# A change to a kernel

A Trainium2 kernel in raw Bass. Each change is traced through the code before it is run; then its result is given, and at the end why.

## The inputs

From the reference program:

~~~python
D_MODEL = 1024
BATCH = 1
SEQ = 256
DEPTH = 2
N_META = 16
LEAD = 128
PAD = LEAD - N_META
Q_BLOCK = 128
CHUNK = 64
EPS = 1e-6
NEG_INF = -1e30
MLA_HEADS = 8
MLA_Q_LORA = 256
MLA_KV_LORA = 128
MLA_NOPE = 64
MLA_ROPE = 32
MLA_V = 64
MLA_QK = MLA_NOPE + MLA_ROPE
MLA_VW = MLA_HEADS * MLA_V
ROPE_THETA = 10000.0
GLA_HEADS = 4
GLA_DK = 64
GLA_DV = 128
GLA_KW = GLA_HEADS * GLA_DK
GLA_VW = GLA_HEADS * GLA_DV
GLA_GATE_RANK = 16
GLA_GATE_NORM = 16.0
HGRN_HEADS = 4
HGRN_DK = 128
HGRN_DV = 128
HGRN_KW = HGRN_HEADS * HGRN_DK
HGRN_VW = HGRN_HEADS * HGRN_DV
N_BRANCH = 3
IN_SPLITS = (MLA_Q_LORA, MLA_KV_LORA, MLA_ROPE, GLA_KW, GLA_KW, GLA_VW, GLA_GATE_RANK, GLA_VW, HGRN_KW, HGRN_KW, HGRN_VW, HGRN_VW, N_BRANCH * D_MODEL)
IN_COLS = sum(IN_SPLITS)
D_FF = 2816
N_EXPERTS = 8
TOP_K = 2
D_EXPERT = 3584
MOE_BLOCK = 128
N_DENSE = (DEPTH + 1) // 2
N_MOE = DEPTH // 2
kernel_name = 'hybrid_mla_gla_hgrn2_moe_block'
~~~

The reference program's inputs, by name, type and shape:

~~~text
x: float32 [1, 256, 1024]
meta_tokens: float32 [16, 1024]
attn_norm: float32 [2, 1024]
w_in: float32 [2, 1024, 7088]
mla_cq_norm: float32 [2, 256]
w_mla_uq: float32 [2, 256, 768]
mla_ckv_norm: float32 [2, 128]
w_mla_ukv: float32 [2, 128, 1024]
mla_q_norm: float32 [2, 96]
mla_k_norm: float32 [2, 96]
w_gla_g2: float32 [2, 16, 256]
b_gla_g: float32 [2, 256]
gla_o_norm: float32 [2, 128]
hgrn_lower_bounds: float32 [2, 512]
hgrn_o_norm: float32 [2, 128]
w_mla_o: float32 [2, 512, 1024]
w_gla_o: float32 [2, 512, 1024]
w_hgrn_o: float32 [2, 512, 1024]
w_out: float32 [2, 1024, 1024]
ffn_norm: float32 [2, 1024]
w_ff_gate: float32 [1, 1024, 2816]
w_ff_up: float32 [1, 1024, 2816]
w_ff_down: float32 [1, 2816, 1024]
w_router: float32 [1, 1024, 8]
b_router: float32 [1, 8]
w_exp_gate: float32 [1, 8, 1024, 3584]
w_exp_up: float32 [1, 8, 1024, 3584]
w_exp_down: float32 [1, 8, 3584, 1024]
~~~

## The kernel

This version passes the check below. Parts that the changes do not touch are left out, as marked.

~~~python
from contextlib import ExitStack
import concourse.bass as bass
import numpy as np
from concourse import mybir
F32, F32R, I32 = mybir.dt.float32, mybir.dt.float32r, mybir.dt.int32
ALU = mybir.AluOpType
ACT = mybir.ActivationFunctionType
AX = mybir.AxisListType
P = 128
D = 1024
KD = D // P
META = 16
SEQ = 256
T = META + SEQ
DEPTH = 2
EPS = 1e-6
NEG = -1e30
GUARD = 40.0
HEADS, NOPE, ROPE, VDIM = 8, 64, 32, 64
QK = NOPE + ROPE
CH = 64
NCH = 5
LP = NCH * CH
OFF = CH - META
GLA_DK = 64
FF = 2816
NF = FF // P
NE = 8
DE = 3584
SWAP = np.roll(np.arange(ROPE), ROPE // 2)
COL = dict(dq=0, dkv=256, kr=384, gq=416, gk=672, gv=928, gd=1440, r=1456,
           hq=1968, hf=2480, hi=2992, hg=3504, gate=4016)
BLOCKS = ((0, META), (META, P), (META + P, P))
RAW, HI, LOOK, LOOK_LO = 6, 4, 3, 2
MRAW = 14
ROWS = 32
N_T = 3
CAP = ROWS * N_T
NQ = P // ROWS
MAX_ITEMS = 13
PAIR_W = 2 * NQ
DQ = D // NQ
STRIPS = ((0, 1024), (1024, 1024), (2048, 1024), (3072, 512))
WIDE = STRIPS[:-1]
BOTH = 2
HALF_P = P // 2
N_DN = DE // P // 2
def expert_order():
    order, ends = [], []
    for s in range(len(WIDE)):
        for which in range(2):
            order += [(s, which, kt) for kt in range(0, KD, 2)]
            ends.append(len(order) - 1)
    order += [(len(WIDE), BOTH, kt) for kt in range(0, KD, 2)]
    ends += [len(order) - 1] * 2
    return order, ends[0::2], ends[1::2]
GATE_UP, GATE_END, UP_END = expert_order()
GU = len(GATE_UP)
ITEM = GU + N_DN
TURN_AT = 36
def h_block(f):
    s = min(f // 8, len(WIDE))
    return s, f - 8 * s
def turned_at(s, t, j):
    return STRIPS[s][0] * N_T // NQ + (t * (4 if s == len(WIDE) else 8) + j) * ROWS
def hidden_row(b):
    s, j = h_block(b)
    if s < len(WIDE):
        q, f = divmod(np.arange(P), ROWS)
        return STRIPS[s][0] + DQ * q + ROWS * j + f
    back, p = divmod(np.arange(P), HALF_P)
    q, f = divmod(p, ROWS)
    return STRIPS[s][0] + DQ * q + P * (1 - back) + ROWS * j + f
PCOL = {}
def param_columns():
    at = 0
    for name, n in (("attn", 8), ("ffn", 8), ("cq", 2), ("ckv", 1), ("qn", 1), ("kn", 1), ("bg", 2),
                    ("glao", 1), ("hgrno", 1), ("lb", 4)):
        PCOL[name] = at
        at += n
    return at
NPAR = param_columns()
def chunk_cols(c):
    if c == 0:
        return slice(OFF, CH), slice(0, META)
    return slice(c * CH, (c + 1) * CH), slice(META + (c - 1) * CH, META + c * CH)
def live(layer, kind):
    return slice(META if layer == DEPTH - 1 and kind in ("gate", "r", "hg", "wo", "wout") else 0, T)
def asks(layer):
    return META if layer == DEPTH - 1 else 0
def layer_jobs(layer):
    def run(kind, *which):
        return [(kind, i) for i in which]
# ... lines 94 to 103 left out
def ff_jobs(layer):
    jobs = []
    for f in range(NF):
        jobs += [("fg", f), ("fu", f)]
    jobs += [("fd", 3 * m + j) for m in range(8) for j in range(3)]
    return [(layer, k, i) for k, i in jobs]
def tile_shape(kind, i):
    if kind == "wo":
        return 4, 256
    if kind == "fd":
        return min(8, NF - 8 * (i % 3)), P
    return KD, P
# ... lines 116 to 142 left out
def mla_steps(layer):
    out = [("ss", 0), ("vm", 0)]
    for h in range(0, HEADS, 2):
        for s in ("qk", "nrm", "sc", "rc", "pt"):
            out += [(s, h), (s, h + 1)]
        out += [("pv", h + 1)]
    return [(layer, s, i) for s, i in out + [("ot", t) for t in range(4)]]
# ... lines 150 to 157 left out
    late = vt + 3 + (unit == 0)
# ... lines 159 to 165 left out
LATE = dict(ss=(0, 1), vm=(1, 0), qk=(0, 1), nrm=(0, 1), sc=(2, 1), rc=(1, 0), pt=(1, 1), pv=(0, 1),
# ... lines 167 to 195 left out
        for engine, late in zip(shares, (0, *LATE.get(s[1], (0, 0)))):
            shares[engine].setdefault(slot + late, []).append(s)
    return jobs, shares
def bass_hybrid_trunk(nc, A, out):
    jobs, shares = build_schedule()
    NG = len(jobs)
# ... lines 202 to 213 left out
    def J(layer, kind, i):
        return of_job[place[(layer, kind, i)]]
    def takes(part, s):
        return s[1] in part and (s[1] != "kt" or part is PE_PART or (part is ACT_PART) == (s[0] % 3 == 1))
    PE_PART = {"ss", "vm", "qk", "nrm", "sc", "pt", "pv", "gz", "vt", "kt", "ds", "a", "o", "n"}
    ACT_PART = {"ss", "vm", "qk", "nrm", "sc", "rc", "pt", "ot", "gz", "pre", "scan", "mul1", "mul2", "vt", "kt",
                "o"}
    DVE_PART = {"ss", "qk", "ks", "nrm", "sc", "rc", "pt", "pv", "ot", "gz", "scan", "mul1", "mul2", "mul3", "kt",
# ... lines 222 to 224 left out
    MLA_NAMES = {"ss", "vm", "qk", "ks", "nrm", "sc", "rc", "pt", "pv", "ot"}
    for e, (engine, have) in enumerate(zip(shares, (PE_PART, ACT_PART, DVE_PART))):
# ... lines 227 to 231 left out
    def N(where, name, i, engine):
        return number[(where, name, i)][("pe", "act", "dve").index(engine)]
    ORDER = {1: 0, 2: 1, 0: 2}
    def mixed_by(layer, b, m):
        return 16 * layer + 8 * (ORDER[b] - 1) + m + 1
    def heads_of(unit):
        return 4 if unit % 3 == 0 else 2
    with ExitStack() as ctx:
        def sb(name, shape, dt=F32, c=ctx):
            return c.enter_context(nc.sbuf_tensor(name, shape, dt))
        def sem(name):
            return ctx.enter_context(nc.semaphore(name))
        bank = [ctx.enter_context(nc.psum_tensor(f"bank{i}", [P, 512], F32)) for i in range(8)]
# ... lines 245 to 247 left out
        C = sb("C", [P, A["consts"].shape[1]])
# ... lines 249 to 255 left out
        def gate_of(b, m):
            return (O[:, m // 4, m % 4, :], mixed[:, m, :], gt[:, m, :])[b]
# ... lines 258 to 270 left out
        UH = sb("UH", [P, KD, T], F32R, mix)
        UL = sb("UL", [P, KD, T], F32R, mix)
        ez = sb("ez", [P, 2, T], c=mix)
        tok = ExitStack()
        OH = sb("OH", [P, 4, T], F32R, tok)
        OL = sb("OL", [P, 4, T], F32R, tok)
        Q, K, G, B, X, QE, KE = (sb(n, [P, 2, LP], c=tok) for n in ("Q", "K", "G", "B", "X", "QE", "KE"))
# ... lines 278 to 280 left out
        VT = sb("VT", [P, 4, T], c=tok)
        V = sb("V", [P, 2, 512], c=tok)
        V0 = sb("V0", [META, 512], c=tok)
        KLT = sb("KLT", [P, 4, 256], c=tok)
        S = sb("S", [P, 4, 4, P], c=tok)
        AT = sb("AT", [P, 2, T], c=tok)
        AT_RT = sb("AT_RT", [P, 2, T], c=tok)
# ... lines 288 to 290 left out
        O = sb("O", [P, 2, 4, T], c=tok)
# ... lines 292 to 308 left out
        OT = sb("OT", [P, 4, T], c=tok)
        tok.close()
        dense = ExitStack()
        HH = sb("HH", [P, NF, T], F32R, dense)
        HL = sb("HL", [P, NF, T], F32R, dense)
        XH = sb("XH", [P, KD, T], F32R, dense)
        XL = sb("XL", [P, KD, T], F32R, dense)
        dense.close()
        mix.close()
        turned_hs = sb("turned_hs", [P, DE * CAP // P])
        xt = sb("xt", [P, N_T, KD, ROWS])
        utok = sb("utok", [P, 2, D])
        acc = sb("acc", [P, 2, D])
        sg = sb("sg", [P, N_T * DQ])
        hs = sb("hs", [P, N_T * DQ])
        ysb = sb("ysb", [P, N_T, DQ])
        y_last = sb("y_last", [P, N_T, DQ])
        xtok = sb("xtok", [P, D])
        sel = sb("sel", [P, 2, P])
        rt = sb("rt", [P, 14, 2, NE])
        slot, top = sb("slot", [P, 2, 2]), sb("top", [P, 2, 4])
        row_r, slot_min = sb("row_r", [P, 2]), sb("slot_min", [P, 2])
        slot_row = sb("slot_row", [P, 2, 2], I32)
        iit = sb("iit", [1, 16 * NE])
        item_f = sb("item_f", [1, 16])
        it_i = sb("it_i", [1, 16], I32)
        nit_i = sb("nit_i", [1, 2], I32)
        pairs = sb("pairs", [P, 2 * N_T, 2])
        u_strips = sb("u_strips", [P, 2, NQ, KD, ROWS])
        late = sb("late", [P, 2924])
        chunk = [sb(f"chunk{i}", [P, 2048]) for i in range(MRAW)]
        MC = sb("MC", [P, P * 3])
        pair = sb("pair", [P, 2, 2, PAIR_W])
        iota, tri, least = MC[:, 0:P], MC[:, P:2 * P], MC[:, 2 * P:2 * P + NE]
        rows = pairs[:].bitcast(I32)
        xg = xtok[:, 0:N_T * DQ].rearrange("p (t c) -> p t c", t=N_T)
        slots = nc.dram_tensor("slots", ((MAX_ITEMS + 1) * CAP, PAIR_W), F32, kind="Internal").ap()
        u_rows = nc.dram_tensor("u_rows", (3 * P * NQ, DQ), F32, kind="Internal").ap()
        u_whole_rows = u_rows.rearrange("(r q) c -> r (q c)", q=NQ)
        ysum = acc[:].rearrange("p b d -> p (b d)")[:, 0:N_T * DQ].rearrange("p (t c) -> p t c", t=N_T)
        y_rows = nc.dram_tensor("y_rows", (3 * P * NQ, DQ), F32, kind="Internal").ap()
        y_whole = y_rows.rearrange("(r q) c -> r (q c)", q=NQ)
        landed = [sem(f"landed{i}") for i in range(RAW)]
        x_landed = [sem(f"x_landed{i}") for i in range(KD // 2)]
        zero_made, pair_added = sem("zero_made"), sem("pair_added")
        ones_landed, const_landed, par_landed, small_landed = (
            sem("ones_landed"), sem("const_landed"), sem("par_landed"), sem("small_landed"))
        small_used = sem("small_used")
        zeroed, sq_added = sem("zeroed"), sem("sq_added")
# ... lines 358 to 377 left out
        chosen, ranked, items_ready = sem("chosen"), sem("ranked"), sem("items_ready")
        sel_ready, slots_set, pair_landed = sem("sel_ready"), sem("slots_set"), sem("pair_landed")
        slot_row_made, w_made, slots_filled = sem("slot_row_made"), sem("w_made"), sem("slots_filled")
        pairs_loaded, this_made, rows_landed = sem("pairs_loaded"), sem("this_made"), sem("rows_landed")
        u_stored, h_stored, y_added, rows_added = sem("u_stored"), sem("h_stored"), sem("y_added"), sem("rows_added")
        row_step = sem("row_step")
        x_gathered, x_front, x_back = sem("x_gathered"), sem("x_front"), sem("x_back")
        chunk_done, sg_made, h_made, h_turned = sem("chunk_done"), sem("sg_made"), sem("h_made"), sem("h_turned")
        y_made = sem("y_made")
        y_gathered = sem("y_gathered")
        out_stored, rows_stored, last_made = sem("out_stored"), sem("rows_stored"), sem("last_made")
        class Steps:
            def __init__(self, eng, s):
                self.eng, self.s, self.n = eng, s, 0
            def __call__(self, ins):
                ins.then_inc(self.s, 1)
                self.n += 1
            def wait(self):
                self.eng.wait_ge(self.s, self.n)
        def drained(eng, o):
            eng.wait_ge(bank_free[o % 2], o // 2 + 1)
        def tile_source(layer, kind, i):
            r, c = tile_shape(kind, i)
            return A["w_dense"][place[(layer, kind, i)], :, 0:r * c].rearrange("p (r c) -> p r c", r=r), (r, c)
        def expert_chunk(e, k):
            return A["w_exp"][bass.ds(e, 1), k, :, :].rearrange("o p c -> (o p) c")
# ... lines 404 to 415 left out
        def squares_of_act(phase, m):
            return KD * phase - KD // 2 + m + 1 if phase else m // 2 + 1
# ... lines 418 to 423 left out
        def _(sp):
            for n in range(KD // 2):
                sp.dma_start(hT[:, 2 * n:2 * n + 2, :], A["tokens"][:, 2 * n:2 * n + 2, :]).then_inc(x_landed[n], 16)
            sp.dma_start(par[:], A["params"]).then_inc(par_landed, 16)
            for g, (layer, kind, i) in enumerate(jobs):
                if g == 2:
                    sp.dma_start(C[:, 2 * P:], A["consts"][:, 2 * P:]).then_inc(const_landed, 16)
                if layer == DEPTH - 1 and kind == "r" and i == 0:
                    sp.dma_start(wr[:], A["w_router"][0].rearrange("(k p) e -> p k e", p=P)).then_inc(router_landed, 16)
                    sp.dma_start(brb[:], A["b_router"][0:1, :].broadcast_to([P, NE])).then_inc(router_landed, 16)
                if kind == "gk" and i == 0:
                    if layer:
                        drained(sp, J(layer, "dq", 0)["out"] - 1)
                        drained(sp, J(layer, "dq", 0)["out"] - 2)
                    sp.dma_start(wuq[:], A["w_uq"][layer]).then_inc(small_landed, 16)
                    sp.dma_start(wukv[:], A["w_ukv"][layer]).then_inc(small_landed, 16)
                    sp.dma_start(wg2[:], A["w_gla_g2"][layer]).then_inc(small_landed, 16)
                if g >= RAW:
                    sp.wait_ge(stream_done, of_job[g - RAW]["part"] + of_job[g - RAW]["parts"])
                src, (r, c) = tile_source(layer, kind, i)
                sp.dma_start(raw[g % RAW][:, 0:r * c].rearrange("p (r c) -> p r c", r=r), src).then_inc(landed[g % RAW], 16)
            last_wo = J(DEPTH - 1, "wo", 3)
            sp.wait_ge(stream_done, last_wo["part"] + last_wo["parts"])
            sp.wait_ge(mix_done, 16 * DEPTH)
            sp.dma_start(MC[:], A["moe_consts"]).then_inc(moe_const, 16)
            sp.dma_start(pair[:].rearrange("p b n t -> p (b n t)"), A["pair_rows"]).then_inc(pair_landed, 16)
            def load_chunk(e, k):
                sp.dma_start(chunk[k % MRAW][:], expert_chunk(e, k)).then_inc(mlanded[k % MRAW], 16)
            for k in range(MRAW):
                load_chunk(0, k)
            sp.dma_start(slots.rearrange("(p r) t -> p (r t)", p=ROWS), A["slot_rows"]).then_inc(slots_set, 16)
            sp.wait_ge(zeroed, 2)
            sp.dma_start(u_whole_rows[SEQ:SEQ + P, :], xtok[:]).then_inc(u_stored, 16)
            sp.dma_start(y_whole[SEQ:SEQ + P, :], xtok[:]).then_inc(h_stored, 16)
            sp.wait_ge(acc_loaded, 4)
            sp.dma_start(y_whole[0:SEQ, :].rearrange("(b p) d -> p b d", p=P), acc[:]).then_inc(h_stored, 16)
            sp.wait_ge(u_split, 2)
            sp.dma_start(u_whole_rows[0:SEQ, :].rearrange("(b p) d -> p b d", p=P),
                         u_strips[:].rearrange("p b q k f -> p b (q k f)")).then_inc(u_stored, 16)
            sp.wait_ge(items_ready, 2)
            n_items = sp.value_load(nit_i[0:1, 0:1], min_val=1, max_val=MAX_ITEMS)
            n_before = sp.value_load(nit_i[0:1, 1:2], min_val=0, max_val=MAX_ITEMS - 1)
            with nc.Fori(0, n_before, engines=bass.OrderedEngineSet([sp.engine]), hint_back_edge=True) as i:
                e = sp.value_load(it_i[0:1, bass.ds(i, 1)], min_val=0, max_val=NE - 1)
                for k in range(MRAW, ITEM):
                    sp.wait_ge(chunk_done, i * ITEM + (k - MRAW + 1))
                    load_chunk(e, k)
                e = sp.value_load(it_i[0:1, bass.ds(i + 1, 1)], min_val=0, max_val=NE - 1)
                for k in range(MRAW):
                    sp.wait_ge(chunk_done, i * ITEM + (ITEM + k - MRAW + 1))
                    load_chunk(e, k)
            e = sp.value_load(it_i[0:1, bass.ds(n_before, 1)], min_val=0, max_val=NE - 1)
            for k in range(MRAW, ITEM):
                sp.wait_ge(chunk_done, n_before * ITEM + (k - MRAW + 1))
                load_chunk(e, k)
            sp.wait_ge(rows_added, n_before + 1)
            sp.dma_start(out[0].rearrange("(p r) d -> p (r d)", p=P),
                         y_whole[0:SEQ, :].rearrange("(p r) d -> p (r d)", p=P)).then_inc(out_stored, 16)
            sp.wait_ge(out_stored, 16)
            sp.wait_ge(rows_stored, 16 * N_T)
        @block.gpsimd
        def _(pool):
            for g, (layer, kind, i) in enumerate(jobs):
                if g in squares_at and squares_at[g][1]:
                    phase, m = squares_at[g]
                    pool.wait_ge(norm_sq, squares_of_act(phase, m))
                    if m > 1:
                        pool.wait_ge(sq_added, (KD - 2) * (phase - 1) + m - 1)
                    pool.tensor_tensor(gt[:, 0, :], gt[:, 0, :], gt[:, m, :], ALU.add).then_inc(sq_added, 1)
# ... lines 493 to 504 left out
            pool.wait_ge(u_stored, 32)
            pool.wait_ge(h_stored, 32)
            pool.sem_inc(rows_added, 1)
            pool.wait_ge(slots_set, 16)
# ... lines 509 to 511 left out
            for b in range(2):
                for n in range(2):
                    pool.indirect_dma_start(slots, bass.IndirectOffsetOnAxis(slot_row[:, b, n:n + 1], 0),
                                            pair[:, b, n, :], None).then_inc(slots_filled, 16)
            pool.wait_ge(slots_filled, 64)
            def load_pairs(i):
                for q in range(NQ):
                    pool.dma_start(pairs[q * ROWS:(q + 1) * ROWS, :, :],
                                   slots[bass.ds(i * CAP, 2 * CAP), 2 * q:2 * q + 2].rearrange(
                                       "(t p) c -> p t c", p=ROWS)).then_inc(pairs_loaded, 16)
                pool.wait_ge(pairs_loaded, i * (16 * NQ) + 16 * NQ)
                pool.sem_inc(this_made, 1)
            def next_rows(i):
                load_pairs(i)
                pool.wait_ge(x_back, i + 1)
                pool.sem_inc(row_step, 1)
                for t in range(N_T):
                    pool.indirect_dma_start(xg[:, t, :], None, u_rows[:],
                                            bass.IndirectOffsetOnAxis(rows[:, N_T + t, 0:1], 0)).then_inc(rows_landed, 16)
            def add_rows(i):
                for t in range(N_T):
                    pool.wait_ge(y_made, i * N_T + (N_T + t + 1))
                    pool.sem_inc(row_step, 1)
                    pool.indirect_dma_start(y_rows[:], bass.IndirectOffsetOnAxis(rows[:, t, 0:1], 0), ysb[:, t, :],
                                            None, compute_op=ALU.add).then_inc(y_added, 16)
                pool.wait_ge(y_added, i * (16 * N_T) + 16 * N_T)
                pool.sem_inc(rows_added, 1)
            with nc.Fori(0, n_before, engines=bass.OrderedEngineSet([pool.engine]), hint_back_edge=True) as i:
                next_rows(i)
                add_rows(i)
            next_rows(n_before)
            for t in range(N_T):
                pool.indirect_dma_start(y_last[:, t, :], None, y_rows[:],
                                        bass.IndirectOffsetOnAxis(rows[:, t, 0:1], 0)).then_inc(y_gathered, 16)
            pool.wait_ge(out_stored, 16)
            for t in range(N_T):
                pool.wait_ge(last_made, t + 1)
                pool.indirect_dma_start(out[0].rearrange("r (q c) -> (r q) c", q=NQ),
                                        bass.IndirectOffsetOnAxis(rows[:, t, 0:1], 0), ysum[:, t, :], None,
                                        bounds_check=SEQ * NQ - 1, oob_is_err=False).then_inc(rows_stored, 16)
        @block.scalar
        def _(act):
            st = Steps(act, act_step)
            A_ = nc.scalar.activation
            def split_hi(g):
                layer, kind, i = jobs[g]
                n = tile_source(layer, kind, i)[1]
                n = n[0] * n[1]
                act.wait_ge(landed[g % RAW], 16 * (g // RAW + 1))
                if g >= HI:
                    act.wait_ge(stream_done, of_job[g - HI]["part"] + of_job[g - HI]["parts"])
                A_(hi[g % HI][:, 0:n], raw[g % RAW][:, 0:n], ACT.Copy).then_inc(hi_made, 1)
            def square(phase, m):
                if phase == 0:
                    act.wait_ge(x_landed[m // 2], 16)
                else:
                    drained(act, norm_after[phase] + m)
                A_(gt[:, m, :], hT[:, m, :], ACT.Square).then_inc(norm_sq, 1)
            def raw_hi(m):
                drained(act, norm_after[1] + m)
                A_(XH[:, m, :], hT[:, m, :], ACT.Copy,
                   scale=par[:, 0, PCOL["ffn"] + m:PCOL["ffn"] + m + 1]).then_inc(x_hi, 1)
            def root(phase):
                act.wait_ge(norm_sum, phase + 1)
                st(A_(rr[:], bank[2][:, 0:T], ACT.Ln, bias=eps[:, 0:1], scale=1.0 / D))
                st.wait()
                A_(rr[:], rr[:], ACT.Exp, scale=-0.5).then_inc(norm_r, 1)
            def norm(phase):
                if phase:
                    square(phase, KD - 1)
                root(phase)
                for k in range(KD):
                    act.wait_ge(u_whole, KD * whole_before[phase] + k + 1)
                    A_(UH[:, k, :], mixed[:, k, :], ACT.Copy).then_inc(u_hi, 1)
            def sigmoid(x, ps, made, read):
                A_(x, ps, ACT.Relu, bias=guard[:, 0:1]).then_inc(read[0], 1)
                act.wait_ge(*read)
                st(A_(x, x, ACT.Exp, bias=guard[:, 0:1], scale=-1.0))
                st.wait()
                st(A_(x, x, ACT.Ln, bias=1.0))
                st.wait()
                A_(x, x, ACT.Exp, scale=-1.0).then_inc(made, 1)
# ... lines 594 to 631 left out
            def mixture_hi(g):
                layer, kind, i = jobs[g]
                if kind == "wo" and ORDER[i // 4] == 2:
                    for m in (2 * i, 2 * i + 1):
                        act.wait_ge(mix_done, mixed_by(layer, 0, m))
                        c = live(layer, kind)
                        A_(UH[:, m, c], mixed[:, m, c], ACT.Copy).then_inc(mixed_hi, 1)
# ... lines 639 to 696 left out
            def la(unit, name, i):
                scale = 1.0 / 16 if unit % 3 == 0 else 1.0
                layer = unit // 3
                L = bank[6 + i % 2]
# ... lines 701 to 796 left out
            for b in range(2):
                for half in range(2):
                    act.wait_ge(turned_h, 2 * b + half + 1)
                    A_(acc[:, b, half * 512:(half + 1) * 512], bank[2 + 4 * b + half][:], ACT.Copy).then_inc(acc_loaded, 1)
            for b in range(2):
                A_(u_strips[:, b, :, :, :], utok[:, b, :].rearrange("p (k q f) -> p q k f", q=NQ, f=ROWS),
# ... lines 803 to 811 left out
            with nc.Fori(0, n_items, engines=bass.OrderedEngineSet([act.engine]), hint_back_edge=True) as i:
                for k in range(ITEM):
                    if k in GATE_END:
# ... lines 815 to 818 left out
                        A_(sg[p0:P, 0:2 * DQ], bank[0][0:n, 0:2 * DQ], ACT.Silu)
                        A_(sg[p0:P, 2 * DQ:3 * DQ], bank[1][0:n, 0:DQ], ACT.Silu).then_inc(sg_made, 1)
                    if k == ITEM - 1:
                        act.wait_ge(chunk_done, i * ITEM + ITEM)
                        act.wait_ge(this_made, i + 1)
                        act.wait_ge(rows_added, i + 1)
                        for t in range(N_T):
                            A_(ysb[:, t, :], bank[4 + t // 2][:, t % 2 * DQ:(t % 2 + 1) * DQ], ACT.Copy, scale=pairs[:, t, 1:2]).then_inc(y_made, 1)
        @block.vector
        def _(dve):
            st = Steps(dve, dve_step)
            E = nc.vector
            TT, TS, STT, CP = E.tensor_tensor, E.tensor_scalar, E.scalar_tensor_tensor, E.tensor_copy
            def split_lo(g):
                layer, kind, i = jobs[g]
                n = tile_source(layer, kind, i)[1]
                n = n[0] * n[1]
                dve.wait_ge(hi_made, g + 1)
                TT(lo[g % RAW][:, 0:n], raw[g % RAW][:, 0:n], hi[g % HI][:, 0:n].bitcast(F32),
                   ALU.subtract).then_inc(lo_made, 1)
            def norm(phase, gain):
                dve.wait_ge(norm_r, phase + 1)
                for k in range(KD + 2):
                    if k < KD:
                        STT(mixed[:, k, :], hT[:, k, :], gain[:, k:k + 1], rr[:], ALU.mult, ALU.mult).then_inc(u_whole, 1)
                    if k >= 2:
                        m = k - 2
                        dve.wait_ge(u_hi, KD * whole_before[phase] + m + 1)
                        TT(UL[:, m, :], mixed[:, m, :], UH[:, m, :].bitcast(F32), ALU.subtract).then_inc(u_ready, 1)
            def polish(roots):
                for r, a, x, n in roots:
                    st(STT(a, r, -0.5 / n, r, ALU.mult, ALU.mult))
                st.wait()
                for r, a, x, n in roots:
                    st(STT(a, x, EPS * n, a, ALU.add, ALU.mult))
                st.wait()
                for r, a, x, n in roots:
                    st(STT(r, a, 1.5, r, ALU.add, ALU.mult))
                st.wait()
            def zero_pads():
                for t in (Q, K, G):
                    st(E.memset(t[:, :, 0:OFF], 0.0))
                st(E.memset(AT[:], 0.0))
                st(E.memset(KLT[:], 0.0))
                st(E.memset(rl[:], 0.0))
            def evacuate(g):
# ... lines 865 to 872 left out
                if kind == "gk":
                    dve.wait_ge(stream_done, j["part"] + 1)
                    CP(K[:, i, OFF:LP], ps).then_inc(free, 1)
                elif kind == "gd":
                    for n, t in ((0, "qn"), (1, "kn")):
# ... lines 878 to 896 left out
                elif kind == "q":
                    dve.wait_ge(logit_read, j["exp"] + 1)
                    CP(Q[:, i % 2, OFF:LP], ps).then_inc(free, 1)
                elif kind in ("r", "hg"):
                    dve.wait_ge(logit_read, j["exp"] + 1)
# ... lines 902 to 918 left out
                elif kind in ("wout", "fd"):
# ... lines 920 to 922 left out
                    if kind == "wout" and layer == DEPTH - 1:
                        drained(dve, o)
                        TS(mixed[:, m, c], hT[:, m, c], gains[-1][:, m:m + 1], None, ALU.mult).then_inc(u_whole, 1)
                elif kind == "fg":
                    dve.wait_ge(stream_done, j["part"] + 1)
# ... lines 928 to 941 left out
            def raw_lo(m):
                dve.wait_ge(x_hi, m + 1)
                STT(XL[:, m, :], hT[:, m, :], par[:, 0, PCOL["ffn"] + m:PCOL["ffn"] + m + 1],
                    XH[:, m, :].bitcast(F32), ALU.mult, ALU.subtract).then_inc(x_ready, 1)
            def finish(g):
                layer, kind, i = jobs[g]
# ... lines 948 to 956 left out
                if kind == "wo" and ORDER[i // 4] == 2:
                    for m in (2 * i, 2 * i + 1):
                        dve.wait_ge(mixed_hi, KD * layer + m + 1)
                        TT(UL[:, m, c], mixed[:, m, c], UH[:, m, c].bitcast(F32), ALU.subtract).then_inc(u_ready, 1)
                if kind == "f":
                    t = i % 2
# ... lines 963 to 967 left out
                    st.wait()
                    TS(K[:, t, OFF:LP], x, -1.0, 1.0, ALU.mult, ALU.add).then_inc(f_ready, 1)
                elif kind == "q":
                    dve.wait_ge(exp_made, j["exp"] + 1)
# ... lines 972 to 974 left out
                elif kind in ("r", "hg"):
# ... lines 976 to 983 left out
                    st.wait()
                    TT(OL[:, i, c], x, OH[:, i, c].bitcast(F32), ALU.subtract).then_inc(silu_done, 1)
            def mla(layer, name, i):
                p = i % 2
# ... lines 988 to 1050 left out
                elif name == "pt":
                    dve.wait_ge(mla_psum, N(layer, name, i, "pe"))
                    CP(ptm[:, p, asks(layer):], Ma[0:META, asks(layer):T]).then_inc(mla_dve, 1)
                elif name == "pv":
                    dve.wait_ge(mla_psum, N(layer, name, i, "pe"))
                    CP(OT[:, i // 2, asks(layer):], bank[2][:, asks(layer):T]).then_inc(mla_dve, 1)
                elif name == "ot":
                    dve.wait_ge(mla_act, N(layer, name, i, "act"))
                    c = slice(asks(layer), T)
                    TT(OL[:, i, c], OT[:, i, c], OH[:, i, c].bitcast(F32), ALU.subtract).then_inc(mla_dve, 1)
            def la(unit, name, i):
                layer, u = divmod(unit, 3)
                L = bank[6 + i % 2]
                chunks = lambda t: t[:].rearrange("p t (c j) -> p (t c) j", j=CH)
                if name == "gz":
# ... lines 1066 to 1069 left out
                    st.wait()
                    TT(G[:, :, OFF:LP], G[:, :, OFF:LP], X[:, :, OFF:LP], ALU.subtract).then_inc(la_dve, 1)
                elif name == "scan":
                    if u == 0:
# ... lines 1074 to 1080 left out
                    ref = chunks(B)[:, :, CH // 2 - 1:CH // 2].broadcast_to([P, 2 * NCH, CH])
                    TT(chunks(X), chunks(B), ref, ALU.subtract).then_inc(la_dve, 1)
                elif name == "mul1":
                    dve.wait_ge(la_act, N(unit, "scan", 0, "act"))
# ... lines 1085 to 1094 left out
                elif name == "mul2":
                    dve.wait_ge(la_dve, N(unit, "mul1", 0, "dve"))
                    end = chunks(B)[:, :, CH - 1:CH].broadcast_to([P, 2 * NCH, CH])
                    TT(chunks(X), end, chunks(B), ALU.subtract).then_inc(la_dve, 1)
                elif name == "mul3":
                    dve.wait_ge(la_act, N(unit, "mul2", 0, "act"))
                    TT(K[:], K[:], X[:], ALU.mult).then_inc(la_dve, 1)
                elif name == "kt":
                    dve.wait_ge(la_psum, N(unit, name, i, "pe"))
                    if i == 0:
                        st(CP(KLT[0:META, 0, :], L[0:META, 0:256]))
                        st(CP(KLT[0:CH, 1, :], L[0:CH, 256:512]))
                        CP(KLT[CH:P, 2, :], L[CH:P, 256:512]).then_inc(la_dve, 1)
                    else:
                        CP(KLT[0:CH, 3, :], L[0:CH, 0:256]).then_inc(la_dve, 1)
                elif name == "ds":
                    dve.wait_ge(la_psum, N(unit, name, i, "pe"))
# ... lines 1112 to 1147 left out
                elif name == "n":
                    dve.wait_ge(la_psum, N(unit, name, i, "pe"))
                    g = par[:, layer, PCOL["glao" if u == 0 else "hgrno"]:][:, 0:1]
                    where = O[:, 0, i, :] if u == 0 else O[:, 1, 2 * (u - 1) + i, :]
                    TS(where[:, asks(layer):], L[:, asks(layer):T], g, None, ALU.mult).then_inc(la_dve, 1)
            E.memset(ez[:], 0.0).then_inc(zero_made, 1)
            st(E.memset(guard[:], GUARD))
# ... lines 1155 to 1171 left out
            st(TT(lbt[:, 1, :], l0, lbt[:, 0, :], ALU.subtract))
            TT(lbt[:, 2, :], l1, lbt[:, 0, :], ALU.subtract).then_inc(lb_sub, 1)
            dve.wait_ge(lb_exp, 1)
            st(TT(lbt[:, 3, :], lbt[:, 1, :], lbt[:, 2, :], ALU.add))
# ... lines 1176 to 1185 left out
            st.wait()
            TS(lbp[:, :, 1, :], lbp[:, :, 0, :], -1.0, 1.0, ALU.mult, ALU.add).then_inc(lb_ready, 1)
            phase = 1
            for g in range(NG):
# ... lines 1190 to 1210 left out
            R = lambda n: rt[:, n, :, :]
# ... lines 1212 to 1215 left out
            def pick_first(which, values, eq, sel):
                st(E.tensor_reduce(top[:, :, which:which + 1], values, AX.X, ALU.max))
                st.wait()
                st(TT(eq, values, top[:, :, which:which + 1].broadcast_to([P, 2, NE]), ALU.is_equal))
                st.wait()
                for b in range(2):
                    st(E.tensor_tensor_scan(tmp[:, b, :], eq[:, b, :], eq[:, b, :], 0.0, ALU.add, ALU.bypass))
                st.wait()
                st(STT(sel, tmp, 1.0, eq, ALU.is_equal, ALU.mult))
                st.wait()
# ... lines 1226 to 1229 left out
            TT(cs, s1, s2, ALU.add).then_inc(chosen, 1)
            TT(top[:, :, 2], top[:, :, 1], top[:, :, 0], ALU.subtract).then_inc(router_diff, 1)
            nb, end, start = (R(9 + n)[:, 0, :] for n in range(3))
            at = rt[:, 0:2, :, :]
# ... lines 1234 to 1265 left out
            st.wait()
            TS(it_i[:], item_f[:], float(NE - 1), None, ALU.min).then_inc(items_ready, 1)
            st(CP(nit_i[:, 0:1], end[0:1, NE - 1:NE]))
            TS(nit_i[:, 1:2], end[0:1, NE - 1:NE], 1.0, None, ALU.subtract).then_inc(items_ready, 1)
            dve.wait_ge(router_exp, 1)
            st(TS(top[:, :, 3], top[:, :, 2], 1.0, None, ALU.add))
# ... lines 1272 to 1277 left out
            for q in range(1, NQ):
# ... lines 1279 to 1281 left out
                else:
                    ins.then_inc(w_made, 1)
            TS(slot_row[:], slot[:], 0.0, None, ALU.add).then_inc(slot_row_made, 1)
            dve.sem_inc(h_made, 1)
            dve.sem_inc(h_turned, 1)
            dve.wait_ge(x_gathered, 2)
            CP(xt[:, :, 4:8, :], bank[5][:, 0:4 * CAP].rearrange("p (k t r) -> p t k r", k=4, r=ROWS)).then_inc(x_back, 1)
            dve.wait_ge(items_ready, 2)
            n_items = dve.value_load(nit_i[0:1, 0:1], min_val=1, max_val=MAX_ITEMS)
            with nc.Fori(0, n_items, engines=bass.OrderedEngineSet([dve.engine]), hint_back_edge=True) as i:
                for k in range(ITEM):
# ... lines 1293 to 1311 left out
                        dve.wait_ge(h_made, i * len(STRIPS) + (s_ + 2))
                        at = turned_at(s_, 0, 0)
                        E.transpose(turned_hs[:, at:at + w], hs[:, 0:w]).then_inc(h_turned, 1)
                    if k == TURN_AT:
                        dve.wait_ge(rows_landed, i * (16 * N_T) + 16 * N_T)
                        dve.wait_ge(chunk_done, i * ITEM + GU)
                        E.transpose(xt[:].rearrange("p t k r -> p (t k r)"),
                                    xg.rearrange("p t c -> p (t c)")).then_inc(x_back, 1)
            dve.wait_ge(this_made, n_items)
            dve.wait_ge(y_gathered, 16 * N_T)
            dve.wait_ge(h_stored, 32)
            for t in range(N_T):
                dve.wait_ge(y_made, n_items * N_T + (t + 1))
                TT(ysum[:, t, :], ysb[:, t, :], y_last[:, t, :], ALU.add).then_inc(last_made, 1)
        @block.tensor
        def _(pe):
            MM, TR = pe.matmul, pe.transpose
            def norm(phase):
                for k in range(1, KD, 2) if phase == 0 else (KD - 2, KD - 1):
                    ins = sum_squares(phase, k)
                ins.then_inc(norm_sum, 1)
            def sum_squares(phase, m):
                if phase and m < KD - 1:
                    pe.wait_ge(sq_added, (KD - 2) * phase)
                    return MM(bank[2][:, 0:T], ones, gt[:, 0, :], start=True, stop=False)
                if phase == 0:
                    pe.wait_ge(pair_added, m // 2 + 1)
                else:
                    pe.wait_ge(norm_sq, squares_of_act(phase, m))
                return MM(bank[2][:, 0:T], ones, gt[:, m, :], start=phase == 0 and m == 1, stop=m == KD - 1)
            def product(ps, g, k, row, xh_, xl_, first, last, c0=0):
                h, l = hi[g % HI][:, c0:c0 + P], lo[g % RAW][:, c0:c0 + P]
                MM(ps, h, xh_, start=first, stop=False)
                MM(ps, h, xl_, start=False, stop=False)
                return MM(ps, l, xh_, start=False, stop=last)
# ... lines 1347 to 1390 left out
            def mla(layer, name, i):
# ... lines 1392 to 1418 left out
                elif name == "nrm":
# ... lines 1420 to 1422 left out
                    M = Ma if p else Mb
# ... lines 1424 to 1457 left out
            def la(unit, name, i):
                layer, u = divmod(unit, 3)
                L = bank[6 + i % 2]
# ... lines 1461 to 1539 left out
            def keep_busy(n):
                for _ in range(n):
                    MM(bank[3][:, 0:T], ez[:, 0, 0:P], ez[:, 0, :], start=True, stop=True)
# ... lines 1543 to 1548 left out
            def logits(k):
                pe.wait_ge(u_whole, KD * whole_before[len(norm_before) + 1] + k + 1)
                for b in range(2):
                    ins = MM(bank[4 + b][:, 0:NE], mixed[:, k, META + b * P:META + (b + 1) * P], wr[:, k, :],
                             start=k == 0, stop=k == KD - 1)
                return ins
# ... lines 1555 to 1584 left out
            def turn_tokens(src, first, b, done):
                for half in range(2):
                    for k in range(4):
                        ins = TR(bank[first + half][:, k * P:(k + 1) * P],
                                 src[:, 4 * half + k, META + b * P:META + (b + 1) * P], ident)
                    ins.then_inc(done, 1)
# ... lines 1591 to 1605 left out
            def gather():
                for half in range(2):
                    for k in range(4):
                        for b in range(2):
                            c0 = (4 * half + k) * P
                            ins = MM(bank[4 + half][:, k * CAP:(k + 1) * CAP], utok[:, b, c0:c0 + P], sel[:, b, 0:CAP],
                                     start=b == 0, stop=b == 1)
                    ins.then_inc(x_gathered, 1)
# ... lines 1614 to 1619 left out
            with nc.Fori(0, n_items, engines=bass.OrderedEngineSet([pe.engine]), hint_back_edge=True) as i:
                for k in range(ITEM):
# ... lines 1622 to 1639 left out
                    else:
                        d = k - GU
                        if d == 0:
                            pe.wait_ge(y_made, i * N_T + N_T)
                        for r in range(2):
                            f = 2 * d + r
# ... lines 1646 to 1648 left out
                            for t in range(N_T):
                                at = turned_at(s_, t, j)
                                for q in range(NQ):
                                    ins = MM(bank[4 + t // 2][q * ROWS:(q + 1) * ROWS, t % 2 * DQ:(t % 2 + 1) * DQ],
                                             turned_hs[:, at:at + ROWS],
                                             w_[:, (r * NQ + q) * DQ:(r * NQ + q + 1) * DQ],
                                             start=f == 0 and t % 2 == 0, stop=f == DE // P - 1,
                                             skip_group_check=t < 2)
                    ins.then_inc(chunk_done, 1)
CONSTS = [("ident", P), ("ones", P), ("cos", T), ("smask", 432), ("cmask", P),
          ("reset", LP), ("pair", P)]
def constants():
    c = {n: np.zeros((P, w), np.float32) for n, w in CONSTS}
    p = np.arange(P)
    c["ident"][p, p] = 1
    c["ones"][:] = 1
    half = ROPE // 2
    inv = np.float32(10000.0) ** (-np.arange(half, dtype=np.float32) / np.float32(half))
    ang = np.arange(T, dtype=np.float32)[None, :] * inv[:, None].astype(np.float32)
    c["cos"][NOPE:QK] = np.concatenate([np.cos(ang)] * 2)
    c["cos"][QK:P] = np.concatenate([-np.sin(ang), np.sin(ang)])
    for c0, q0, n in ((0, META + P, T), (T, META, META + P), (T + META + P, 0, META)):
        c["smask"][:, c0:c0 + n] = np.where(np.arange(n)[None, :] <= q0 + p[:, None], 0, NEG)
    j, i = np.arange(CH)[:, None], np.arange(CH)[None, :]
    c["cmask"][0:CH, 0:CH] = j <= i
    c["cmask"][CH:P, CH:P] = j <= i
    c["pair"][:] = p[:, None] // NOPE == p[None, :] // NOPE
    c["reset"][:] = (np.arange(LP) % CH != 0)[None, :]
    out = np.concatenate([c[n] for n, _ in CONSTS], 1).astype(np.float32)
    moe = np.concatenate([np.tile(np.arange(P)[None, :], (P, 1)), p[:, None] < p[None, :],
                          np.zeros((P, P))], 1).astype(np.float32)
    moe[:, 2 * P] = -1
    return out, moe
WEIGHTS = ["w_gla_g2", "w_router", "b_router"]
def expert_chunks(a):
    out = np.empty((NE, ITEM, P, 2048), np.float32)
    of_h = np.concatenate([hidden_row(b) for b in range(DE // P)])
    gu = [np.asarray(a[n])[0].reshape(NE, KD, P, DE) for n in ("w_exp_gate", "w_exp_up")]
    for k, (s, which, kt) in enumerate(GATE_UP):
        c0, w = STRIPS[s]
        for n, m in enumerate((0, 1) if which == BOTH else (which,)):
            part = gu[m][:, kt:kt + 2, :, c0:c0 + w].transpose(0, 2, 1, 3)
            out[:, k].reshape(NE, P, 2, 1024)[:, :, :, n * w:(n + 1) * w] = part
    dn = np.asarray(a["w_exp_down"])[0][:, of_h].reshape(NE, N_DN, 2, P, D)
    out[:, GU:] = dn.transpose(0, 1, 3, 2, 4).reshape(NE, N_DN, P, 2048)
    return out
def lay_out(a):
    ins = {n: np.ascontiguousarray(a[n]) for n in WEIGHTS + []}
# ... lines 1697 to 1732 left out
def kernel(**inputs):
    import concourse.bacc as _bacc
    from concourse.bass_utils import run_bass_kernel_spmd as _run
    nc = _bacc.Bacc("TRN2", target_bir_lowering=False, num_devices=1)
    arrays = {f"in_{n}": a for n, a in lay_out(inputs).items()}
    A = {n[3:]: nc.dram_tensor(n, a.shape, mybir.dt.from_np(a.dtype), kind="ExternalInput").ap()
         for n, a in arrays.items()}
    out = nc.dram_tensor("out", (1, SEQ, D), F32, kind="ExternalOutput").ap()
    bass_hybrid_trunk(nc, A, out)
    return _run(nc, [arrays], core_ids=[0]).results[0]["out"]
~~~

## The check

Each version is built for the chip and then run in the instruction-level simulator with its race detector on. The run must end, and the outputs must be finite and agree with the reference within bounds. A version can fail by a data race, a semaphore race, a deadlock, NaN or inf, wrong values, a read of memory that it has not written, or a refusal by the build. The simulator fills memory that was never written with NaN and refuses most reads of bytes that still belong to an earlier tile. The race detector takes semaphore waits and drains, with what follows from them, as order. Queue order serves between TensorE's matmuls and transposes, except in the row-tile case below; on another engine it does not order a compute instruction's write after an earlier compute instruction's read, whatever the distance. It also counts as data races, when nothing orders them, two engines on one PSUM bank and 32-partition quadrant, reads included; two matmuls from different row tiles of one tiling mode into one bank and quadrant; and two Pool instructions in which different Q7 cores both read or both write the same 16 partitions, the cores being counted from each operand's start partition. A wait on an engine's compute instruction covers its earlier compute instructions. Most reads of SBUF or PSUM bytes last written under another tensor's name are refused, padding included.

## Change 1, to the kernel above

~~~diff
--- before.py
+++ after.py
@@ -322,7 +322,7 @@
         sg = sb("sg", [P, N_T * DQ])
         hs = sb("hs", [P, N_T * DQ])
         ysb = sb("ysb", [P, N_T, DQ])
-        y_last = sb("y_last", [P, N_T, DQ])
+        home = sb("home", [P, N_T, SEQ])
         xtok = sb("xtok", [P, D])
         sel = sb("sel", [P, 2, P])
         rt = sb("rt", [P, 14, 2, NE])
@@ -333,19 +333,19 @@
         item_f = sb("item_f", [1, 16])
         it_i = sb("it_i", [1, 16], I32)
         nit_i = sb("nit_i", [1, 2], I32)
-        pairs = sb("pairs", [P, 2 * N_T, 2])
+        pairs, tok_f = sb("pairs", [P, 2 * N_T, 2]), sb("tok_f", [P, 2, N_T])
         u_strips = sb("u_strips", [P, 2, NQ, KD, ROWS])
-        late = sb("late", [P, 2924])
+        late = sb("late", [P, 2918])
         chunk = [sb(f"chunk{i}", [P, 2048]) for i in range(MRAW)]
         MC = sb("MC", [P, P * 3])
         pair = sb("pair", [P, 2, 2, PAIR_W])
+        strip_no = MC[:, 2 * P + NE:2 * P + NE + 1]
         iota, tri, least = MC[:, 0:P], MC[:, P:2 * P], MC[:, 2 * P:2 * P + NE]
         rows = pairs[:].bitcast(I32)
         xg = xtok[:, 0:N_T * DQ].rearrange("p (t c) -> p t c", t=N_T)
         slots = nc.dram_tensor("slots", ((MAX_ITEMS + 1) * CAP, PAIR_W), F32, kind="Internal").ap()
         u_rows = nc.dram_tensor("u_rows", (3 * P * NQ, DQ), F32, kind="Internal").ap()
         u_whole_rows = u_rows.rearrange("(r q) c -> r (q c)", q=NQ)
-        ysum = acc[:].rearrange("p b d -> p (b d)")[:, 0:N_T * DQ].rearrange("p (t c) -> p t c", t=N_T)
         y_rows = nc.dram_tensor("y_rows", (3 * P * NQ, DQ), F32, kind="Internal").ap()
         y_whole = y_rows.rearrange("(r q) c -> r (q c)", q=NQ)
         landed = [sem(f"landed{i}") for i in range(RAW)]
@@ -384,8 +384,8 @@
         x_gathered, x_front, x_back = sem("x_gathered"), sem("x_front"), sem("x_back")
         chunk_done, sg_made, h_made, h_turned = sem("chunk_done"), sem("sg_made"), sem("h_made"), sem("h_turned")
         y_made = sem("y_made")
-        y_gathered = sem("y_gathered")
-        out_stored, rows_stored, last_made = sem("out_stored"), sem("rows_stored"), sem("last_made")
+        y_loaded, home_made, y_home = sem("y_loaded"), sem("home_made"), sem("y_home")
+        out_stored, last_made = sem("out_stored"), sem("last_made")
         class Steps:
             def __init__(self, eng, s):
                 self.eng, self.s, self.n = eng, s, 0
@@ -477,10 +477,13 @@
                 sp.wait_ge(chunk_done, n_before * ITEM + (k - MRAW + 1))
                 load_chunk(e, k)
             sp.wait_ge(rows_added, n_before + 1)
-            sp.dma_start(out[0].rearrange("(p r) d -> p (r d)", p=P),
-                         y_whole[0:SEQ, :].rearrange("(p r) d -> p (r d)", p=P)).then_inc(out_stored, 16)
-            sp.wait_ge(out_stored, 16)
-            sp.wait_ge(rows_stored, 16 * N_T)
+            sp.dma_start(acc[:], y_whole[0:SEQ, :].rearrange("(b p) d -> p b d", p=P)).then_inc(y_loaded, 16)
+            for b in range(2):
+                for half in range(2):
+                    sp.wait_ge(last_made, 4 * b + 2 * half + 2)
+                    sp.dma_start(out[0, b * P:(b + 1) * P, half * 512:(half + 1) * 512],
+                                 acc[:, b, half * 512:(half + 1) * 512]).then_inc(out_stored, 16)
+            sp.wait_ge(out_stored, 64)
         @block.gpsimd
         def _(pool):
             for g, (layer, kind, i) in enumerate(jobs):
@@ -540,15 +543,6 @@
                 next_rows(i)
                 add_rows(i)
             next_rows(n_before)
-            for t in range(N_T):
-                pool.indirect_dma_start(y_last[:, t, :], None, y_rows[:],
-                                        bass.IndirectOffsetOnAxis(rows[:, t, 0:1], 0)).then_inc(y_gathered, 16)
-            pool.wait_ge(out_stored, 16)
-            for t in range(N_T):
-                pool.wait_ge(last_made, t + 1)
-                pool.indirect_dma_start(out[0].rearrange("r (q c) -> (r q) c", q=NQ),
-                                        bass.IndirectOffsetOnAxis(rows[:, t, 0:1], 0), ysum[:, t, :], None,
-                                        bounds_check=SEQ * NQ - 1, oob_is_err=False).then_inc(rows_stored, 16)
         @block.scalar
         def _(act):
             st = Steps(act, act_step)
@@ -1318,11 +1312,25 @@
                         E.transpose(xt[:].rearrange("p t k r -> p (t k r)"),
                                     xg.rearrange("p t c -> p (t c)")).then_inc(x_back, 1)
             dve.wait_ge(this_made, n_items)
-            dve.wait_ge(y_gathered, 16 * N_T)
-            dve.wait_ge(h_stored, 32)
-            for t in range(N_T):
-                dve.wait_ge(y_made, n_items * N_T + (t + 1))
-                TT(ysum[:, t, :], ysb[:, t, :], y_last[:, t, :], ALU.add).then_inc(last_made, 1)
+            st(CP(tok_f[:, 0, :], rows[:, 0:N_T, 0]))
+            st.wait()
+            st(TS(tok_f[:, 0, :], tok_f[:, 0, :], 1.0 / NQ, strip_no, ALU.mult, ALU.subtract))
+            st.wait()
+            st(TS(tok_f[:, 1, :], tok_f[:, 0, :], float(P), None, ALU.subtract))
+            st.wait()
+            for b in range(2):
+                for t in range(N_T):
+                    ins = TS(home[:, t, b * P:(b + 1) * P], iota, tok_f[:, b, t:t + 1], None, ALU.is_equal)
+                    if (b, t) == (1, N_T - 1):
+                        ins.then_inc(home_made, 1)
+                    else:
+                        st(ins)
+            dve.wait_ge(y_loaded, 16)
+            for b in range(2):
+                dve.wait_ge(y_home, b + 1)
+                for q in range(NQ):
+                    c = slice(q * DQ, (q + 1) * DQ)
+                    TT(acc[:, b, c], acc[:, b, c], bank[q][:, b * DQ:(b + 1) * DQ], ALU.add).then_inc(last_made, 1)
         @block.tensor
         def _(pe):
             MM, TR = pe.matmul, pe.transpose
@@ -1655,6 +1663,15 @@
                                              start=f == 0 and t % 2 == 0, stop=f == DE // P - 1,
                                              skip_group_check=t < 2)
                     ins.then_inc(chunk_done, 1)
+            pe.wait_ge(home_made, 1)
+            for b in range(2):
+                for t in range(N_T):
+                    pe.wait_ge(y_made, n_items * N_T + (t + 1))
+                    for q in range(NQ):
+                        ins = MM(bank[q][:, b * DQ:(b + 1) * DQ], home[q * ROWS:(q + 1) * ROWS, t, b * P:(b + 1) * P],
+                                 ysb[q * ROWS:(q + 1) * ROWS, t, :], start=b == 0 and t == 0, stop=t == N_T - 1,
+                                 skip_group_check=True)
+                ins.then_inc(y_home, 1)
 CONSTS = [("ident", P), ("ones", P), ("cos", T), ("smask", 432), ("cmask", P),
           ("reset", LP), ("pair", P)]
 def constants():
@@ -1678,6 +1695,7 @@
     moe = np.concatenate([np.tile(np.arange(P)[None, :], (P, 1)), p[:, None] < p[None, :],
                           np.zeros((P, P))], 1).astype(np.float32)
     moe[:, 2 * P] = -1
+    moe[:, 2 * P + NE] = p // ROWS / NQ
     return out, moe
 WEIGHTS = ["w_gla_g2", "w_router", "b_router"]
 def expert_chunks(a):
~~~

### Trace

1. The diff, hunk by hunk.
- `y_last` [P,3,256] becomes `home` [P,3,256], same size.
- `tok_f` [P,2,3] added, `late` shrinks 2924→2918; `strip_no` is column 2P+NE = 264 of `MC`.
- The `ysum` view of `acc` is removed.
- Semaphores `y_gathered`, `rows_stored` go; `y_loaded`, `home_made`, `y_home` come.
- SP tail: loads `y_whole` into `acc`, then four stores to `out` gated by `last_made`.
- Pool tail: gather into `y_last` and scatter to `out` removed.
- DVE tail: builds `tok_f`, `home`; adds `bank[q]` columns `b*DQ` into `acc`.
- PE tail: 24 matmuls into `bank[0..3]`, row tile q, incrementing `y_home` per b.
- Constants: `moe[:, 264] = p // ROWS / NQ`.

2. Space. `tok_f` adds 6 floats and `late` loses 6; `home` equals `y_last`. The net change is nil apart from alignment, and the total cannot be formed from the printed lines.

3. Values of `home`. `load_pairs` gives partitions of strip q the columns `2*q:2*q+2` of `slots`; `rows[:, t, 0]` indexed `y_rows`, whose row is `r*4+q`. So `rows/4 - strip_no` = r + q/4 − q/4 = r, exact in fp32. `tok_f[:,1]` = r − 128. `is_equal` with `iota` (0..127) yields a one-hot row for tokens in block b; a padding row r ≥ 256 would match nothing. The contents of `pair_rows` and `slot_rows` come from `lay_out`, which is left out. `MC` lands by `moe_const`, and `iota` and column 264 belong to the same DMA. `tok_f` steps are separated by `st.wait()`.

4. Are `pairs` the last item's when DVE reads them? `this_made` is incremented once per `load_pairs`; the calls are i = 0..n_before−1 and then n_before, n_items in all by the printed lines. `dve.wait_ge(this_made, n_items)` therefore covers the last load, and no later DMA writes `pairs`. Rows `0:N_T` belong to item n_before, the last one. That read is ordered.

5. Matmul operands. lhsT `home[32q:32q+32, t, b*128:(b+1)*128]` is K=32, M=128; rhs `ysb[32q:32q+32, t, :]` is K=32, N=256, starting on the same partition 32q. The Trainium skill, "TensorE: Matmul & The Clock Gate", allows row positions 0/32/64/96 when they match the operands' start. Each row tile q writes its own `bank[q]`, so no two new row tiles share a bank. `home_made` rides on the last DVE write, covering the five earlier ones. `y_made` reaches `n_items*3 + t+1` after ACT's last three copies, the same count the removed DVE wait used.

6. Accumulation bits. `start=b == 0 and t == 0` clears the written-bits of the whole `bank[q]` on all quadrants (M=128). For b=0: t=0 overwrites columns 0:256, t=1,2 add. For b=1: columns 256:512 have clear bits, t=0 overwrites, t=1,2 add. The sums would be right; `skip_group_check=True` is set.

7. Earlier users of banks 0..3. ACT's `Silu` reads of `bank[0]`, `bank[1]` precede its `ysb` copies, and PE waits on `y_made`, which covers ACT's earlier instructions. DVE's loop reads precede `home_made`. Earlier PE matmuls finish before `chunk_done` reaches `i*ITEM+ITEM`, which ACT waits on before incrementing `y_made`. Earlier accesses are all ordered before the new writes.

8. PE writes for b=1 against DVE reads for b=0. PE trip b=0: 12 matmuls, the last with `.then_inc(y_home, 1)`, y_home = 1. PE trip b=1 begins with `pe.wait_ge(y_made, n_items*3+1)`, already met, and writes `bank[q][:, 256:512]` on all 128 partitions for q = 0..3. DVE trip b=0: `dve.wait_ge(y_home, 1)`, then `TT(acc[:, 0, c], acc[:, 0, c], bank[q][:, 0:256], ...)` reads the same banks, all partitions. Is there any order between the b=1 matmuls and these reads? DVE's other waits are `y_loaded` (an SP DMA after `rows_added`, which does not derive from the PE tail) and `this_made`. `y_home` ≥ 1 covers only the b=0 matmuls. PE never waits on `last_made` or any DVE semaphore after `home_made`. So neither side is ordered after the other. The columns are disjoint, but the Trainium skill, "PSUM — Partial Sum Buffer", states that two engines on one bank and quadrant collide even at different addresses, and the check counts this as a data race. The missing order holds for every n_items and every schedule: a PSUM bank conflict on `bank[0]` first.

9. The load into `acc`. Earlier accesses: ACT's writes (`acc_loaded`, waited by SP at 4) and SP's store of `acc` to `y_whole` (`h_stored`). Pool waits `h_stored` ≥ 32 before the first `sem_inc(rows_added, 1)`, and SP waits `rows_added` ≥ n_before+1 ≥ 1, so the dropped `dve.wait_ge(h_stored, 32)` is replaced by that chain. The accumulating scatters are covered too: `add_rows` waits `y_added` before each increment, and n_before+1 is the final count. DVE waits `y_loaded` ≥ 16, a single DMA.

10. Stores to `out`. DVE increments `last_made` once per (b,q): values 1..8. SP waits 2, 4, 6, 8. b=0, half 0 needs q=0,1 (count 2); half 1 needs q=2,3 (4); b=1 needs 6 and 8. Each store reads columns that DVE does not write again, and the four regions cover `out` once. `out_stored` is waited only at the full 64, so no partial count is ambiguous.

11. Removed Pool waits. `out_stored` and `last_made` guarded only the removed scatter. Pool now ends on the gathers of `next_rows(n_before)`, which DVE waits for through `rows_landed` at `i*48+48` on the last trip. All new waits are reachable: `home_made` needs no PE tail work, `y_home` follows `home_made` and `y_made`, `last_made` follows both, so no cycle forms.

12. Operand legality on DVE. Each `TT` has one SBUF and one PSUM input; `CP` reads an int32 view into fp32, values below 1536; both pointer scalars are fp32 [P,1] in SBUF starting at partition 0. These fit the engine's rules.

13. Weighing. Values, counts and space hold on the printed lines, and the build is expected to accept the row-tiled matmuls. The one fault found is step 8: the b=1 matmuls into `bank[0..3]` are unordered with DVE's b=0 reads of the same banks and quadrants, on every schedule. The forecast is a failure by data race, a PSUM bank conflict at the tail.

Verdict before the run: it fails with a data race (chance of passing: 4 in 100).

### Result

The version failed with a data race.

~~~text
PsumBankConflict: PSUM bank conflict (core 0): DVE READ(bank0) and the earlier PE WRITE(bank0) both use PSUM bank 0, partitions 0-31, and nothing orders them: the earlier instruction is PE instruction #14018 and engine DVE is only synchronized with PE instructions through #14009.
Prior Instruction I-14223 :  PE Matmult wait:S[y_made]>=R[PE_tmp_14205] out=[dt.float32@bank0_set+256:[[512, 128], [1, 256]]] in=[dt.float32@ysb_set+512:[[768, 32], [1, 256]], dt.float32@home_set+640:[[768, 32], [1, 128]]] start_tensor_calc=False stop_tensor_calc=True tile_size=(32, 128) tile_position=(0, 0) 
Current Instruction I-6153 : DVE TensorTensor wait:S[y_home]>=1 out=[dt.float32@acc_set:[[2048, 128], [1, 256]]] in=[dt.float32@acc_set:[[2048, 128], [1, 256]], dt.float32@bank0_set:[[512, 128], [1, 256]]] op=AluOpType.add  update:S[last_made]++1
~~~

## Why change 1 failed

Another version passed the same check. Against the failing version:

~~~diff
--- before.py
+++ after.py
@@ -1330,7 +1330,7 @@
                 dve.wait_ge(y_home, b + 1)
                 for q in range(NQ):
                     c = slice(q * DQ, (q + 1) * DQ)
-                    TT(acc[:, b, c], acc[:, b, c], bank[q][:, b * DQ:(b + 1) * DQ], ALU.add).then_inc(last_made, 1)
+                    TT(acc[:, b, c], acc[:, b, c], bank[4 * b + q][:, 0:DQ], ALU.add).then_inc(last_made, 1)
         @block.tensor
         def _(pe):
             MM, TR = pe.matmul, pe.transpose
@@ -1668,9 +1668,8 @@
                 for t in range(N_T):
                     pe.wait_ge(y_made, n_items * N_T + (t + 1))
                     for q in range(NQ):
-                        ins = MM(bank[q][:, b * DQ:(b + 1) * DQ], home[q * ROWS:(q + 1) * ROWS, t, b * P:(b + 1) * P],
-                                 ysb[q * ROWS:(q + 1) * ROWS, t, :], start=b == 0 and t == 0, stop=t == N_T - 1,
-                                 skip_group_check=True)
+                        ins = MM(bank[4 * b + q][:, 0:DQ], home[q * ROWS:(q + 1) * ROWS, t, b * P:(b + 1) * P],
+                                 ysb[q * ROWS:(q + 1) * ROWS, t, :], start=t == 0, stop=t == N_T - 1)
                 ins.then_inc(y_home, 1)
 CONSTS = [("ident", P), ("ones", P), ("cos", T), ("smask", 432), ("cmask", P),
           ("reset", LP), ("pair", P)]
~~~

The tail's matmuls write both token blocks into the same four banks, `bank[q][:, b * DQ:(b + 1) * DQ]`, while VectorE adds block 0 out of them after only `dve.wait_ge(y_home, b + 1)`. `y_home` reaches 1 on the last b=0 matmul. TensorE goes on into b=1, whose `y_made` waits were already met for b=0, and never waits on `last_made`.

The message names this pair. I-14223 writes `bank0_set+256` from `ysb_set+512` and `home_set+640` = 2·256 + 128, so b=1, t=2, q=0; it is the ninth matmul of b=1, and 14009 + 9 = 14018. I-6153 waits `y_home>=1` and reads columns 0:256 of bank 0.

The deciding rule comes from the stated check and agrees with the Trainium skill, "PSUM — Partial Sum Buffer": two engines on one bank and quadrant collide even at disjoint columns. By that page a run on the chip goes wrong where the two overlap: it ends with an error status, and the reader mostly gets wrong data.

The repair cures it. With `bank[4 * b + q][:, 0:DQ]` in both hunks, b=1 writes banks 4..7 while VectorE reads 0..3, and `start=t == 0` opens each group in its own bank. The wait on `y_made` at t=2 covers ScalarE's reads of banks 4 and 5, but only because b=0 has already passed it.

The trace in hindsight. Step 8 decided it, with the right bank, pair of engines and semaphore value. Step 3 rested on left-out lines for the contents of `pair_rows` and `slot_rows`, and step 7 on the partly printed item loops; the passing version keeps the `tok_f` and `home` lines, so its simulator pass settles step 3 for this check. For step 6, the version built and ran with `skip_group_check=True`. Step 6's claim that the sums in the shared bank would be right is not run, since the race stopped the run and the repair replaced those flags. The trace named no second fault.

To carry over. When a change packs several matmul groups into column ranges of one PSUM bank and signals the reader after each group, check whether the next group's matmuls wait for the reader of the previous one; disjoint columns in the same bank and quadrant give no protection.
